# A change to a kernel

A Trainium2 kernel in raw Bass. Each change is traced through the code before it is run; then its result is given, and at the end why.

## The inputs

From the reference program:

~~~python
D_MODEL = 2048
BATCH = 1
SEQ = 256
DEPTH = 2
HEAD_DIM = 64
A_Q_HEADS = D_MODEL // (2 * HEAD_DIM)
A_KV_HEADS = 2
A_WINDOW = 128
B_HEADS = D_MODEL // (2 * HEAD_DIM)
C_HEADS = D_MODEL // HEAD_DIM
C_PAIRS = ((128, 1), (512, 4), (2048, 16))
BLOCK = 128
D_FF = ((8 * D_MODEL // 3 + 255) // 256) * 256
N_EVEN = (DEPTH + 1) // 2
N_ODD = DEPTH // 2
EVEN_IN = (A_Q_HEADS + 2 * A_KV_HEADS + 3 * B_HEADS) * HEAD_DIM
EVEN_OUT = (A_Q_HEADS + B_HEADS) * HEAD_DIM
ODD_IN = 3 * C_HEADS * HEAD_DIM
ODD_OUT = C_HEADS * HEAD_DIM
RMS_EPS = 1e-6
kernel_name = 'hybrid_swa_sink_stickbreak_dilated'
_drawn_inputs = setup_inputs
def setup_inputs(seed: int = 0) -> dict:
    key = jax.random.key(seed)
    ks = jax.random.split(key, 15)
    def normal(k, shape, scale):
        return jax.random.normal(k, shape, jnp.float32) * scale
    out_scale = (2.0 * DEPTH) ** -0.5
    return {
        'x': normal(ks[0], (BATCH, SEQ, D_MODEL), 1.0),
        'attn_norm': 1.0 + normal(ks[1], (DEPTH, D_MODEL), 0.1),
        'ffn_norm': 1.0 + normal(ks[2], (DEPTH, D_MODEL), 0.1),
        'even_w_in': normal(ks[3], (N_EVEN, D_MODEL, EVEN_IN), D_MODEL ** -0.5),
        'even_q_norm': 1.0 + normal(ks[4], (N_EVEN, HEAD_DIM), 0.1),
        'even_k_norm': 1.0 + normal(ks[5], (N_EVEN, HEAD_DIM), 0.1),
        'even_sinks': normal(ks[6], (N_EVEN, A_Q_HEADS), 0.5),
        'even_w_out': normal(ks[7], (N_EVEN, EVEN_OUT, D_MODEL), EVEN_OUT ** -0.5 * out_scale),
        'odd_w_in': normal(ks[8], (N_ODD, D_MODEL, ODD_IN), D_MODEL ** -0.5),
        'odd_q_norm': 1.0 + normal(ks[9], (N_ODD, HEAD_DIM), 0.1),
        'odd_k_norm': 1.0 + normal(ks[10], (N_ODD, HEAD_DIM), 0.1),
        'odd_w_out': normal(ks[11], (N_ODD, ODD_OUT, D_MODEL), ODD_OUT ** -0.5 * out_scale),
        'ffn_w_gate': normal(ks[12], (DEPTH, D_MODEL, D_FF), D_MODEL ** -0.5),
        'ffn_w_up': normal(ks[13], (DEPTH, D_MODEL, D_FF), D_MODEL ** -0.5),
        'ffn_w_down': normal(ks[14], (DEPTH, D_FF, D_MODEL), D_FF ** -0.5 * out_scale),
    }
def setup_inputs(seed=0):
    import zlib
    import numpy as np
    out = dict(_drawn_inputs(seed))
    spreads = {}
    factors = {'even_q_norm': 6.21,
     'even_k_norm': 5.646,
     'even_sinks': 23.683,
     'odd_q_norm': 4.162,
     'odd_k_norm': 4.096}
    for name, (base, spread) in spreads.items():
        noise = np.random.default_rng([zlib.crc32(name.encode()), seed]).standard_normal(out[name].shape)
        drawn = base * np.exp(spread * noise) if base else spread * noise
        out[name] = __import__('jax').numpy.asarray(drawn.astype(out[name].dtype))
    for name, factor in factors.items():
        out[name] = (out[name] * factor).astype(out[name].dtype)
    return out
~~~

## The kernel

This version passes the check below. Parts that the changes do not touch are left out, as marked.

~~~python
from contextlib import ExitStack, contextmanager
import numpy as np
import concourse.bass as bass
from concourse import mybir
F32 = mybir.dt.float32
F32R = mybir.dt.float32r
ALU = mybir.AluOpType
ACT = mybir.ActivationFunctionType
AX_X = mybir.AxisListType.X
P = 128
HD = 64
GROUP = 8
NB = 512
CHUNK = 4 * NB
HALF = CHUNK // 2
RAW = 4
SPLIT = 4
AHEAD = 3
EPS = 1e-6
NEG = -1e30
PLAIN_Q, PLAIN_K = -1, -2
S384 = 3 * P
PAIRS = GROUP // 2
FOUR = (0, 1, 2, 3)
GROUPS_A = ((4, 7, 10, 13, 16, 19, 22, 25, 28, 31, 34), (0, 1, 2, 3, None, 4, 5, 6, 7))
FIRST_B = ((38, 41, 44, 47, 50, 53), FOUR)
SLOTS24 = ((1, 5, 9, 13, 17, 21), FOUR)
class Count:
    def __init__(self):
        self.c, self.per, self.i = 0, 0, None
    def past(self, n):
        return self.i is not None or self.c >= n
    def value(self, more=0, unit=1):
        at = (self.c + more) * unit
        return at if self.i is None else self.i * (self.per * unit) + at
    def slot(self, ring, more=0):
        assert self.per % ring == 0
        return (self.c + more) % ring
    def turn(self, ring, more=0, plus=0, unit=1):
        at = ((self.c + more) // ring + plus) * unit
        return at if self.i is None else self.i * (self.per // ring * unit) + at
class Counts:
    def __init__(self):
        self.half = Count()
        self.chunk = Count()
        self.x = Count()
        self.xT = Count()
        self.rms = Count()
        self.norm = Count()
        self.qkT = Count()
        self.pair = Count()
        self.hT = Count()
        self.kt = Count()
        self.sets = [Count(), Count()]
    @contextmanager
    def loop(self, eng, rounds, sets=(0, 0), **per):
        known = {"half": self.half, "chunk": self.chunk, "norm": self.norm, "qkT": self.qkT, "pair": self.pair,
                 "hT": self.hT, "kt": self.kt}
        every = [(v, per.get(k, 0)) for k, v in known.items()] + list(zip(self.sets, sets))
        start = [v.c for v, _ in every]
        with eng.Fori(0, rounds) as i:
            for v, k in every:
                v.i, v.per = (i, k) if k else (None, 0)
            yield i
            for (v, k), c in zip(every, start):
                assert v.c == c + k, (v.c, c, k)
                v.i, v.c, v.per = None, c + rounds * k, 0
def steps_at(slots, k, kind):
    at, pairs = slots
    out = []
    for i, t in enumerate(at):
        qk, mid, pv = (pairs[v] if 0 <= v < len(pairs) else None for v in (i, i - 1, i - 2))
        gone = sum(v is not None for v in pairs[:max(i - 2, 0)])
        if t == k:
            last = [("qk", qk, gone), ("hi", pv, gone)]
            out += [("mid", mid, gone), ("pv", pv, gone)] + (last if kind == "stick" else last[::-1])
        if t + 1 == k:
            out += [("scale", qk, gone), ("lo", pv, gone)]
    return [step for step in out if step[1] is not None]
def make_constants(n_a, n_c):
# ... lines 81 to 88 left out
    parts = {
# ... lines 90 to 96 left out
        "slopes": np.tile(np.concatenate([2.0 ** (-8.0 * np.arange(1, n_a + 1) / n_a),
# ... lines 98 to 102 left out
def decoder_kernel(nc, widths, x_in, attn_norm, ffn_norm, even_w_in, even_q_norm, even_k_norm, even_sinks,
                   even_w_out, odd_w_in, odd_q_norm, odd_k_norm, odd_w_out, w_gate, w_up, w_down,
                   consts, c_mask_in, out):
    _, SEQ, D = x_in.shape
    FF = w_gate.shape[2]
    MT = SEQ // P
    KT = D // P
    JB = D // NB
    FB = FF // NB
    FK = FF // P
    NA = even_sinks.shape[1]
    NC = D // HD
    CG = NC // GROUP
    assert MT == 2 and KT == 16 and JB == 4 and NA == 2 * GROUP and FF % NB == 0
    AQ, AK = NA * HD, 2 * HD
# ... lines 118 to 121 left out
    BIG = ("minus_dist", "a_mask", "b_keep", "b_mask", "tri", "ones")
    CONSTS = len(widths) - 1 - len(BIG) + 8 + 1
    HALVES = 4 + 8 * 8 + 2 * 4 * 8 + 3 * CG * 8 + 2 * (2 * FB * 8 + FK * 2)
    BQ = AQ + 2 * AK
    with ExitStack() as ctx:
        def sb(name, shape, dt, stack=ctx):
            return stack.enter_context(nc.sbuf_tensor(name, shape, dt))
        def sem(name):
            return ctx.enter_context(nc.semaphore(name))
# ... lines 131 to 137 left out
        with ExitStack() as s1:
            stage_hi = sb("stage_hi", [P, 4, SEQ], F32R, s1)
            stage_lo = sb("stage_lo", [P, 4, SEQ], F32R, s1)
            hT = sb("hT", [P, FK, SEQ], F32, s1)
            silu_g = sb("silu_g", [P, MT, NB], F32, s1)
            hid = sb("hid", [P, MT, NB], F32, s1)
        oT_hi = sb("oT_hi", [P, KT, SEQ], F32R)
        oT_lo = sb("oT_lo", [P, KT, SEQ], F32R)
        q_nat = sb("q_nat", [P, MT, NB], F32)
        k_nat = sb("k_nat", [P, MT, NB], F32)
        v_nat = sb("v_nat", [P, MT, NB], F32)
        qT = sb("qT", [P, 4, SEQ], F32)
        kT = sb("kT", [P, 4, SEQ], F32)
        sq = sb("sq", [P, MT, NB], F32)
        s_buf = sb("s_buf", [P, 2, S384], F32)
        p_buf = sb("p_buf", [P, 2, S384], F32)
        t_buf = sb("t_buf", [P, 2, S384], F32)
        c = {n: sb(n, [P, w], F32) for n, w in widths.items()}
        ident = c["ident"]
        gains = sb("gains", [P, 2 * 2 * KT], F32)
        qk_gain = sb("qk_gain", [P, 4], F32)
        sinks = sb("sinks", [P, NA], F32)
        sumsq = sb("sumsq", [P, MT, JB], F32)
        msq = sb("msq", [P, MT], F32)
# ... lines 162 to 169 left out
        acc = [ctx.enter_context(nc.psum_tensor(f"acc{i}", [P, NB], F32)) for i in range(4)]
        work_all = ctx.enter_context(nc.psum_tensor("work", [P, 4, NB], F32))
        work = [work_all[:, i, :] for i in range(4)]
# ... lines 173 to 182 left out
        acc_free = [sem(f"acc_free{i}") for i in range(2)]
# ... lines 184 to 201 left out
        pt_ready = sem("pt_ready")
        log_ready = sem("log_ready")
        mid_ready = sem("mid_ready")
        o_done = sem("o_done")
        ohi_ready = sem("ohi_ready")
        oT_ready = sem("oT_ready")
        hT_done = sem("hT_done")
        hT_ready = sem("hT_ready")
        shi_ready = sem("shi_ready")
        slo_ready = sem("slo_ready")
        abs_ready = sem("abs_ready")
        exp_ready = sem("exp_ready")
        sum_made = sem("sum_made")
# ... lines 215 to 225 left out
        def xT_banks(j, pair):
            return (work[0:2], work[2:4], acc[0:2])[j % 2 if pair is None else pair]
        def heads_view(t):
            return t.rearrange("p m (h d) -> p (m h) d", d=HD)
        k_dup = k_nat[:, 0, :].rearrange("p (m n) -> p m n", m=MT)
        def score_banks(j, kind):
            b0 = 0 if kind == "soft" else 2 * (j % 2)
            return work_all[:, b0:b0 + 2, 0:S384]
        def out_banks(j, kind):
            b0 = 2 if kind == "soft" else 2 * (j % 2)
            return work_all[:, b0:b0 + 2, S384:NB]
        def both(t):
            return t.unsqueeze(1).broadcast_to([P, 2, S384])
        def taken_out(eng, n):
            for free, taken in zip(acc_free, n.sets):
                if taken.past(1):
                    eng.wait_ge(free, taken.value())
        def walk(eng, e):
# ... lines 244 to 246 left out
            def half(**what):
                e.half(**what)
                n.half.c += 1
            def evacuate(dst, acc_set):
                e.evacuate(dst, acc_set)
                n.sets[acc_set].c += 1
            def xT(gain, j, needs=None, pair=None):
                e.xT(gain, j, needs, pair)
                n.xT.c += 1
            def norm_b(t):
                e.norm_b(t)
                n.norm.c += 1
            def qkT(src, dst, gain):
                e.qkT(src, dst, gain)
                n.qkT.c += 1
            def attend(slots, k, kind, kt0, layer_c=None, kv=None):
                for what, j, gone in steps_at(slots, k, kind):
                    e.attend(what, j, gone, kind, kt0, layer_c, kv)
                if k == slots[0][-1] + 1:
                    n.pair.c += sum(v is not None for v in slots[1])
            def block(acc_set, src=(xT_hi, xT_lo), extra=None, first=False, added=None):
                x0 = n.xT.c // JB * JB if n.xT.c % JB else n.xT.c - JB
                for k in range(8):
                    half(src=src, kts=(2 * k, 2 * k + 1), acc_set=acc_set, start=k == 0, stop=k == 7,
                         needs=(xT_ready, x0 + k // 2 + 1) if first else None, added=added)
                    if extra:
                        extra(k)
            def residual(banks):
                e.residual(banks)
                n.x.c += 1
            def down_residual(j, behind=0):
                e.down_residual(j, behind)
                n.x.c += 1
            def rms(step):
                if 0 <= step < JB:
                    e.squares(step)
                if step == JB:
                    e.rms()
                    n.rms.c += 1
# ... lines 286 to 309 left out
            def feed_forward(layer):
                x0 = n.x.c
                def with_gate(k):
                    if k == 1:
                        xT(2 + layer, 3, x0)
                    rms(k - 2)
                block(0, extra=with_gate, first=True, added=x0 - 1)
                e.gate(0)
                n.sets[0].c += 1
                block(1, added=x0)
                e.up(1)
                n.sets[1].c += 1
                def hidden(j):
                    e.hidden(j)
                    n.hT.c += 1
                def ff_block(j, extra=None):
                    block(0, extra=lambda k: hidden(j) if k == 2 else None)
                    e.gate(0)
                    n.sets[0].c += 1
                    block(1, extra=extra)
                    e.up(1)
                    n.sets[1].c += 1
                def stage(kt, slot):
                    e.stage(kt, slot)
                    n.kt.c += 1
                with n.loop(eng, FB - 2, half=16, sets=(1, 1), hT=1) as j:
                    ff_block(j)
                ff_block(FB - 2, lambda k: stage(0, 0) if k == 5 else None)
                def rows(at, tiles=4, start=False):
                    for t in range(tiles):
                        half(down=0, stage=t, start=start and t == 0)
                        if start and t == 0:
                            hidden(FB - 1)
                        stage(at + t + 1, (t + 1) % 4)
                        half(down=1, stage=t, start=start and t == 0)
                rows(0, start=True)
                with n.loop(eng, FK // 4 - 2, half=8, kt=4) as j:
                    rows(j * 4 + 4)
                rows(FK - 4, tiles=2)
                x0 = n.x.c
                stage(FK - 1, 3)
                half(down=0, stage=2, staged_since=1)
# ... lines 352 to 375 left out
            def with_a_queries(k):
                rms(k + 1)
                if k == 3:
                    e.evacuate_kv(1)
                    n.sets[1].c += 1
                if k == 4:
                    norm_a(k_dup)
                if k == 6:
                    norm_b(k_dup)
# ... lines 385 to 424 left out
            def with_queries(k):
                if k == 0:
                    down_residual(3, 1)
                if k == 1:
                    xT(1, 2, x0, pair=1)
                if k == 3:
                    xT(1, 3, x0 + 1, pair=0)
                rms(k - 2)
# ... lines 433 to 442 left out
                def at(t):
                    attend(SLOTS24, t, "soft", g * 4, slope0)
                    if t in (11, 19):
                        norm_a(q_nat if t == 11 else k_nat)
                    if t in (14, 22):
                        norm_b(q_nat if t == 14 else k_nat)
                    if t == 21:
                        qkT(q_nat, qT, 2)
# ... lines 451 to 460 left out
            feed_forward(1)
        def nothing(*args, **named):
            return None
        class Steps:
            def __init__(self, begin=nothing, first_split=nothing, half=nothing, evacuate=nothing,
                         evacuate_kv=nothing, xT=nothing, norm_a=nothing, norm_b=nothing, qkT=nothing,
                         attend=nothing, partial=nothing, residual=nothing, down_residual=nothing,
                         squares=nothing, rms=nothing, gate=nothing, up=nothing, hidden=nothing, stage=nothing):
                self.n, self.begin, self.first_split = None, begin, first_split
                self.half, self.evacuate, self.evacuate_kv, self.xT = half, evacuate, evacuate_kv, xT
                self.norm_a, self.norm_b, self.qkT, self.attend = norm_a, norm_b, qkT, attend
                self.partial, self.residual, self.down_residual = partial, residual, down_residual
                self.squares, self.rms = squares, rms
                self.gate, self.up, self.hidden, self.stage = gate, up, hidden, stage
        block = ctx.enter_context(nc.Block())
        @block.sync
        def _(sp):
            n = Counts()
            def chunk(src, tiles=None):
                if n.chunk.past(RAW):
                    sp.wait_ge(lo_ready, n.chunk.value(1 - RAW, unit=2))
                s = n.chunk.slot(RAW)
                dst = raw[:, s, :]
                if tiles:
                    dst = dst.rearrange("p (t n) -> p t n", t=tiles)
                sp.dma_start(dst, src).then_inc(raw_loaded[s], 16)
                n.chunk.c += 1
            def columns(w, cols, which=range(KT // 4)):
                wv = w.rearrange("(c t p) n -> c p t n", t=4, p=P)
                for k in which:
                    chunk(wv[k][:, :, cols], 4)
            def out_projection(w):
                for which in (range(3), [3]):
                    for j in range(JB):
                        columns(w, slice(j * NB, (j + 1) * NB), which)
            def feed_forward(layer):
                with n.loop(sp, FB, chunk=8) as j:
                    columns(w_gate[layer], bass.ds(j * NB, NB))
                    columns(w_up[layer], bass.ds(j * NB, NB))
                with n.loop(sp, FK // 4 - 1, chunk=4) as j:
                    for t in range(4):
                        chunk(w_down[layer][bass.ds(j * (4 * P) + t * P, P), :])
                for t in (FK - 4, FK - 3):
                    chunk(w_down[layer][t * P:(t + 1) * P, :])
                rest = w_down[layer][(FK - 2) * P:, :].rearrange("(t p) n -> p t n", p=P)
                for b in range(2):
                    chunk(rest[:, :, b * HALF:(b + 1) * HALF], 2)
# ... lines 508 to 538 left out
        def _(pool):
            def begin():
                for name in widths:
                    if name not in BIG and name != "ident":
                        pool.dma_start(c[name][:, :],
                                       consts[:, OFF[name]:OFF[name] + widths[name]]).then_inc(const_loaded, 16)
                for col, g in enumerate((even_q_norm, even_k_norm, odd_q_norm, odd_k_norm)):
                    for r in range(2):
                        pool.dma_start(qk_gain[r * HD:(r + 1) * HD, col:col + 1],
                                       g.rearrange("a d -> d a")).then_inc(const_loaded, 16)
                pool.dma_start(sinks[:, :], even_sinks[0:1, :].broadcast_to([P, NA])).then_inc(const_loaded, 16)
                pool.wait_ge(const_loaded, 16 * CONSTS)
            def rms():
                pool.wait_ge(msq_ready, e.n.rms.value(1))
                pool.tensor_tensor(rstd[:, :], msq[:, :], c["half"][:, 0:MT], ALU.pow).then_inc(rstd_ready, 1)
            def norm_b(t):
                pool.wait_ge(hsum_ready, e.n.norm.value(1))
                w = GROUP if t is k_dup else MT * GROUP
                pool.tensor_tensor(hrstd[:, 0:w], hsum[:, 0:w], c["half"][:, 0:w], ALU.pow).then_inc(hrstd_ready, 1)
            e = Steps(begin=begin, rms=rms, norm_b=norm_b)
            walk(pool, e)
        @block.scalar
        def _(act):
            def split(more):
                n = e.n
                if n.half.i is None and n.half.c + more >= HALVES:
                    return
                s, r = n.half.slot(SPLIT, more), n.half.slot(2 * RAW, more)
                act.wait_ge(raw_loaded[r // 2], n.half.turn(2 * RAW, more, plus=1, unit=16))
                if n.half.i is not None or n.half.c + more >= SPLIT:
                    act.wait_ge(half_used, n.half.value(more + 1 - SPLIT))
                act.activation(w_hi[:, s, :], raw[:, r // 2, (r % 2) * HALF:(r % 2 + 1) * HALF],
                               ACT.Copy).then_inc(hi_ready, 1)
            def begin():
                for r, g in ((0, attn_norm), (2 * KT, ffn_norm)):
                    act.dma_start(s_buf[r:r + 2 * KT, 0, 0:P],
                                  g.rearrange("l (t p) -> (l t) p", p=P)).then_inc(gain_loaded, 16)
                act.preload_act_table_set("natural_log_exp_and_others")
                act.wait_ge(gainT_done, 1)
                act.activation(gains[:, :], work[3][:, 0:4 * KT], ACT.Copy).then_inc(gains_ready, 1)
                act.wait_ge(gains_ready, 1)
            def evacuate(dst, acc_set):
                n = e.n
                act.wait_ge(half_used, n.half.value())
                act.wait_ge(rstd_ready, n.rms.value())
                if dst is v_nat:
                    act.wait_ge(o_done, n.pair.value())
                elif n.qkT.past(1):
                    act.wait_ge(qkT_done, n.qkT.value())
                for m in range(MT):
                    last = act.activation(dst[:, m, :], acc[2 * acc_set + m][:, :], ACT.Copy, scale=rstd[:, m:m + 1])
                last.then_inc(acc_free[acc_set], 1)
            def evacuate_kv(acc_set):
                act.wait_ge(half_used, e.n.half.value())
                act.wait_ge(rstd_ready, 1)
                for m in range(MT):
                    for g in range(2):
                        for r in range(2):
                            act.activation(k_dup[:, m, (2 * g + r) * HD:(2 * g + r + 1) * HD],
                                           acc[2 * acc_set + m][:, g * HD:(g + 1) * HD], ACT.Copy,
                                           scale=rstd[:, m:m + 1])
                    last = act.activation(v_nat[:, m, 0:AK], acc[2 * acc_set + m][:, AK:2 * AK], ACT.Copy,
                                          scale=rstd[:, m:m + 1])
                last.then_inc(acc_free[acc_set], 1)
            def xT_high(gain, j, needs, pair):
                act.wait_ge(xT_done, e.n.xT.value(1))
                for t in range(4):
                    kt = 4 * j + t
                    last = act.activation(xT_hi[:, kt, :],
                                          xT_banks(j, pair)[t // 2][:, (t % 2) * SEQ:(t % 2 + 1) * SEQ],
                                          ACT.Copy, scale=gains[:, gain * KT + kt:gain * KT + kt + 1])
                last.then_inc(xhi_ready, 1)
            def squares(j):
                n = e.n
                if n.rms.c == 0:
# ... lines 614 to 616 left out
                if n.rms.c or j:
                    act.wait_ge(sumsq_ready, n.rms.c * JB + j)
                for m in range(MT):
                    waste = (t_buf, p_buf)[m][:, :, :].rearrange("p a b -> p (a b)")[:, 0:NB]
                    last = act.activation(waste, x[:, m, j * NB:(j + 1) * NB], ACT.Square,
                                          accum_out=sumsq[:, m, j:j + 1])
                last.then_inc(sumsq_ready, 1)
            def qkT(src, dst, gain):
                act.wait_ge(qkT_done, e.n.qkT.value(1))
                if e.n.qkT.c == 0 and e.n.qkT.i is None:
                    act.wait_ge(qgain_made, 1)
                banks = work[2:4] if dst is kT else work[0:2]
                if src is k_dup:
                    banks = banks[0:1]
                scale = {PLAIN_Q: HD ** -0.5, PLAIN_K: 1.0}[gain] if gain < 0 else qk_gain[:, gain:gain + 1]
                for b, bank in enumerate(banks):
                    last = act.activation(dst[:, 2 * b:2 * b + 2, :].rearrange("p a b -> p (a b)"), bank[:, :],
                                          ACT.Copy, scale=scale)
                last.then_inc(qkT_ready, 1)
            def attend(what, j, gone, kind, kt0, slope, kv):
                n = e.n
                pair = n.pair.value(j + 1)
                before = n.pair.value(j) if n.pair.past(1) or j else None
                if what == "hi":
                    act.wait_ge(o_done, pair)
                    dst = oT_hi[:, bass.ds(kt0 + j, 1), :].rearrange("p a (m q) -> p (a m) q", m=MT)
                    act.activation(dst, out_banks(j, kind), ACT.Copy).then_inc(ohi_ready, 1)
                if (what, kind) == ("mid", "soft"):
                    act.wait_ge(mid_done, pair)
                    if before is not None:
                        act.wait_ge(o_done, before)
                    act.activation(t_buf[:, :, :], work_all[:, 2:4, 0:S384], ACT.Copy).then_inc(pt_ready, 1)
                if (what, kind) == ("mid", "stick"):
                    act.wait_ge(s_ready, pair)
                    act.activation(p_buf[:, :, :], p_buf[:, :, :], ACT.Exp).then_inc(pt_ready, 1)
                if (what, kind) == ("qk", "soft"):
                    act.wait_ge(s_ready, pair)
                    if before is not None:
                        act.wait_ge(mid_done, before)
                    for b in range(2):
                        for m, (lo, hi) in enumerate(((0, P), (P, S384))):
                            last = act.activation(p_buf[:, b, lo:hi], s_buf[:, b, lo:hi], ACT.Exp,
                                                  bias=nmax[:, b, m:m + 1], accum_out=den[:, b, m:m + 1])
                        if kv is not None:
                            at = slope + 2 * j + b
                            last = act.activation(sink_e[:, b, :], nmax[:, b, :], ACT.Exp, bias=sinks[:, at:at + 1])
                    last.then_inc(p_made, 1)
                if (what, kind) == ("qk", "stick"):
                    act.wait_ge(s_done, pair)
                    act.wait_ge(mid_ready, before)
                    k = pair - NA // 2
                    act.activation(s_buf[:, :, :], score_banks(j, kind), ACT.Abs).then_inc(abs_ready, 1)
                    act.wait_ge(abs_ready, k)
                    act.activation(s_buf[:, :, :], s_buf[:, :, :], ACT.Exp, scale=-1.0).then_inc(exp_ready, 1)
                    act.wait_ge(exp_ready, k)
                    act.activation(s_buf[:, :, :], s_buf[:, :, :], ACT.Ln, bias=1.0).then_inc(log_ready, 1)
            def gate(acc_set):
                n = e.n
                act.wait_ge(half_used, n.half.value())
                act.wait_ge(rstd_ready, n.rms.value())
                if n.sets[1].past(1):
                    act.wait_ge(acc_free[1], n.sets[1].value())
                for m in range(MT):
                    last = act.activation(silu_g[:, m, :], acc[2 * acc_set + m][:, :], ACT.Silu,
                                          scale=rstd[:, m:m + 1])
                last.then_inc(acc_free[acc_set], 1)
            def hidden(j):
                act.wait_ge(hT_done, e.n.hT.value(1))
                for b in range(2):
                    last = act.activation(hT[:, bass.ds(j * 4 + 2 * b, 2), :].rearrange("p a b -> p (a b)"),
                                          work[2 + b][:, :], ACT.Copy)
                last.then_inc(hT_ready, 1)
            def stage(kt, t):
                n = e.n
                act.wait_ge(hT_ready, n.hT.value())
                if n.kt.past(4):
                    act.wait_ge(half_used, n.half.value(-4))
                act.activation(stage_hi[:, t, :], hT[:, bass.ds(kt, 1), :].rearrange("p a b -> p (a b)"),
                               ACT.Copy).then_inc(shi_ready, 1)
            e = Steps(begin=begin, first_split=split, half=lambda **w: split(AHEAD), evacuate=evacuate,
                      evacuate_kv=evacuate_kv, xT=xT_high, squares=squares, qkT=qkT, attend=attend,
                      gate=gate, hidden=hidden, stage=stage)
            walk(act, e)
        @block.vector
        def _(dve):
            def split(more):
                n = e.n
                if n.half.i is None and n.half.c + more >= HALVES:
                    return
                s, r = n.half.slot(SPLIT, more), n.half.slot(2 * RAW, more)
                dve.wait_ge(hi_ready, n.half.value(more + 1))
                dve.tensor_tensor(w_lo[:, s, :], raw[:, r // 2, (r % 2) * HALF:(r % 2 + 1) * HALF],
                                  w_hi[:, s, :].bitcast(F32), ALU.subtract).then_inc(lo_ready, 1)
            def first_split(k):
                if k < AHEAD - 1:
                    split(k)
            def evacuate_kv(acc_set):
                dve.wait_ge(const_loaded, 16 * CONSTS)
                for col in (0, 2):
                    last = dve.tensor_scalar(qk_gain[:, col:col + 1], qk_gain[:, col:col + 1], HD ** -0.5, None,
                                             ALU.mult)
                last.then_inc(qgain_made, 1)
            def xT_low(gain, j, needs, pair):
                dve.wait_ge(xhi_ready, e.n.xT.value(1))
                for t in range(4):
                    kt = 4 * j + t
                    last = dve.scalar_tensor_tensor(
                        out=xT_lo[:, kt, :], in0=xT_banks(j, pair)[t // 2][:, (t % 2) * SEQ:(t % 2 + 1) * SEQ],
                        scalar=gains[:, gain * KT + kt:gain * KT + kt + 1], in1=xT_hi[:, kt, :].bitcast(F32),
                        op0=ALU.mult, op1=ALU.subtract)
                last.then_inc(xT_ready, 1)
            def rms():
                k = e.n.rms.value(1)
                dve.wait_ge(sumsq_ready, k * JB)
                dve.tensor_reduce(msq[:, :], sumsq[:, :, :], AX_X, ALU.add).then_inc(sum_made, 1)
                dve.wait_ge(sum_made, k)
                dve.tensor_scalar(msq[:, :], msq[:, :], 1.0 / D, EPS, ALU.mult, ALU.add).then_inc(msq_ready, 1)
            def norm_a(t):
                k = e.n.norm.value(1)
                v = heads_view(t)
                w = v.shape[1]
                sqv = sq[:, :, :].rearrange("p m n -> p (m n)")[:, 0:w * HD].rearrange("p (h d) -> p h d", d=HD)
                taken_out(dve, e.n)
                dve.tensor_tensor(sqv, v, v, ALU.mult).then_inc(sq_made, 1)
                dve.wait_ge(sq_made, k)
                dve.tensor_reduce(hsum[:, 0:w], sqv, AX_X, ALU.add).then_inc(hsum_made, 1)
                dve.wait_ge(hsum_made, k)
                dve.tensor_scalar(hsum[:, 0:w], hsum[:, 0:w], 1.0 / HD, EPS, ALU.mult, ALU.add).then_inc(hsum_ready, 1)
            def norm_b(t):
                v = heads_view(t)
                w = v.shape[1]
                dve.wait_ge(hrstd_ready, e.n.norm.value(1))
                dve.tensor_tensor(v, v, hrstd[:, 0:w].unsqueeze(2).broadcast_to([P, w, HD]),
                                  ALU.mult).then_inc(normed, 1)
            def attend(what, j, gone, kind, kt0, slope, kv):
                n = e.n
                pair = n.pair.value(j + 1)
# ... lines 754 to 772 left out
                        last = dve.scalar_tensor_tensor(out=s_buf[:, b, :], in0=c["minus_dist"][:, :],
                                                        scalar=c["slopes"][:, at], in1=work[b][:, 0:S384],
                                                        op0=ALU.mult, op1=ALU.add)
# ... lines 776 to 817 left out
            def partial(banks, j):
                n = e.n
                dve.wait_ge(half_used, n.half.value())
                dve.wait_ge(sumsq_ready, n.rms.value(unit=JB))
                for m in range(MT):
                    xs = x[:, m, j * NB:(j + 1) * NB]
                    last = dve.tensor_tensor(xs, banks[m][:, :], xs, ALU.add)
                last.then_inc(acc_free[j % 2], 1)
            def residual(banks):
                n = e.n
                j = n.x.c % JB
                dve.wait_ge(half_used, n.half.value())
                for s in range(2):
                    dve.wait_ge(acc_free[s], n.sets[s].value())
                for m in range(MT):
                    xs = x[:, m, j * NB:(j + 1) * NB]
                    last = dve.tensor_tensor(xs, banks[m][:, :], xs, ALU.add)
                last.then_inc(x_ready, 1)
            def down_residual(j, behind):
                n = e.n
                final = n.x.c >= 3 * JB
                halves = n.x.c // (2 * JB) * 2 + j // 2
                dve.wait_ge(sumsq_ready, n.rms.value(unit=JB))
                for m in range(MT):
                    at = MT * (j % 2) + m
# ... lines 843 to 851 left out
                    last.then_inc(x_ready, 1)
            def up(acc_set):
                n = e.n
                dve.wait_ge(half_used, n.half.value())
                dve.wait_ge(acc_free[0], n.sets[0].value())
                if n.hT.past(1):
                    dve.wait_ge(hT_done, n.hT.value())
                for m in range(MT):
                    last = dve.scalar_tensor_tensor(out=hid[:, m, :], in0=acc[2 * acc_set + m][:, :],
                                                    scalar=rstd[:, m:m + 1], in1=silu_g[:, m, :],
                                                    op0=ALU.mult, op1=ALU.mult)
                last.then_inc(acc_free[acc_set], 1)
            def stage(kt, t):
                dve.wait_ge(shi_ready, e.n.kt.value(1))
                dve.tensor_tensor(stage_lo[:, t, :], hT[:, bass.ds(kt, 1), :].rearrange("p a b -> p (a b)"),
                                  stage_hi[:, t, :].bitcast(F32), ALU.subtract).then_inc(slo_ready, 1)
            e = Steps(first_split=first_split, half=lambda **w: split(AHEAD - 1), evacuate_kv=evacuate_kv, xT=xT_low,
                      rms=rms, norm_a=norm_a, norm_b=norm_b, attend=attend, partial=partial,
                      residual=residual, down_residual=down_residual, up=up, stage=stage)
            walk(dve, e)
        @block.tensor
        def _(pe):
            def begin():
                pe.wait_ge(gain_loaded, 16 * 3)
                pe.transpose(work[3][:, 0:4 * KT], s_buf[0:4 * KT, 0, 0:P],
                             ident[0:4 * KT, 0:4 * KT]).then_inc(gainT_done, 1)
            def three(out_ps, x_hi, x_lo, wh, wl, start, stop):
                pe.matmul(out_ps, x_hi, wh, start=start, stop=False)
                pe.matmul(out_ps, x_hi, wl, start=False, stop=False)
                return pe.matmul(out_ps, x_lo, wh, start=False, stop=stop)
            def half(src=None, kts=None, acc_set=None, start=False, stop=False, width=NB, needs=None,
                     added=None, down=None, stage=None, staged_since=0):
                n = e.n
                s = n.half.slot(SPLIT)
                pe.wait_ge(lo_ready, n.half.value(1))
                if down is None:
                    if start and n.sets[acc_set].past(1):
                        pe.wait_ge(acc_free[acc_set], n.sets[acc_set].value())
                    if start and added is not None:
                        pe.wait_ge(x_ready, added)
                    if needs is not None:
                        pe.wait_ge(*needs)
                    for a, kt in enumerate(kts):
                        wh, wl = (w[:, s, a * width:(a + 1) * width] for w in (w_hi, w_lo))
                        for m in range(MT):
                            rows = slice(m * P, (m + 1) * P)
                            last = three(acc[2 * acc_set + m][:, 0:width], src[0][:, kt, rows], src[1][:, kt, rows],
                                         wh, wl, start and a == 0, stop and a == len(kts) - 1)
                else:
                    if down == 0:
                        pe.wait_ge(slo_ready, n.kt.value(-staged_since))
                    if start:
                        pe.wait_ge(acc_free[down], n.sets[down].value())
                    for b in (1, 0) if start else (0, 1):
                        if start and (down, b) == (1, 0):
                            pe.wait_ge(hT_ready, n.hT.value())
                        wh, wl = (w[:, s, b * NB:(b + 1) * NB] for w in (w_hi, w_lo))
                        for m in range(MT):
                            rows = slice(m * P, (m + 1) * P)
                            last = three(down_bank[2 * down + b][m][:, :], stage_hi[:, stage, rows],
                                         stage_lo[:, stage, rows], wh, wl, start, stop)
                            if stop and (b, m) != (1, MT - 1):
                                last.then_inc(sums_done, 1)
                last.then_inc(half_used, 1)
            def four_by_two(src, banks, tiles=4):
                for t in range(tiles):
                    for m in range(MT):
                        at = (t % 2) * SEQ + m * P
                        last = pe.transpose(banks[t // 2][:, at:at + P], src(m, t), ident[:, :])
                return last
            def xT(gain, j, needs, pair):
                n = e.n
                if needs is None:
                    pe.wait_ge(x_loaded[j], 32)
                else:
                    pe.wait_ge(x_ready, needs)
                if n.xT.c >= 2:
                    pe.wait_ge(xT_ready, n.xT.c - 1)
                if n.xT.c == 1:
                    pe.wait_ge(gains_ready, 1)
                four_by_two(lambda m, t: x[:, m, (4 * j + t) * P:(4 * j + t + 1) * P],
                            xT_banks(j, pair)).then_inc(xT_done, 1)
            def qkT(src, dst, gain):
                n = e.n
                if gain < 0:
                    taken_out(pe, n)
                else:
                    pe.wait_ge(normed, n.norm.value())
                if dst is kT and n.pair.past(1):
                    pe.wait_ge(oT_ready, n.pair.value())
                banks = work[2:4] if dst is kT else work[0:2]
                four_by_two(lambda m, t: src[:, m, t * P:(t + 1) * P], banks,
                            2 if src is k_dup else 4).then_inc(qkT_done, 1)
            def hidden(j):
                n = e.n
                pe.wait_ge(acc_free[1], n.sets[1].value())
                if n.hT.past(1):
                    pe.wait_ge(hT_ready, n.hT.value())
                four_by_two(lambda m, t: hid[:, m, t * P:(t + 1) * P], work[2:4]).then_inc(hT_done, 1)
            def attend(what, j, gone, kind, kt0, slope, kv):
                n = e.n
                pair = n.pair.value(j + 1)
                rows = [slice(b * HD, (b + 1) * HD) for b in range(2)]
                if what == "pv":
                    pe.wait_ge(pt_ready, pair)
                    if n.pair.past(1) or j:
                        pe.wait_ge(oT_ready, n.pair.value(j))
                    pt, o = t_buf if kind == "soft" else p_buf, out_banks(j, kind)
                    for k, m, first, stop in ((0, 1, True, False), (0, 0, True, True), (1, 1, False, True)):
                        for b in range(2):
                            h = 2 * (j % 4) + b if kv is None else j // 4
                            last = pe.matmul(o[rows[b], m, :], v_nat[:, k, h * HD:(h + 1) * HD],
                                             pt[:, b, (k + m) * P:(k + m + 1) * P], start=first, stop=stop)
                    last.then_inc(o_done, 1)
                if (what, kind) == ("mid", "soft"):
                    pe.wait_ge(mid_ready, pair)
                    if n.pair.past(1) or j:
                        pe.wait_ge(pt_ready, n.pair.value(j))
                    if n.pair.past(1) or gone:
                        pe.wait_ge(oT_ready, n.pair.value(gone))
                    for b in range(2):
                        for k in range(3):
                            last = pe.transpose(work[2 + b][:, k * P:(k + 1) * P], p_buf[:, b, k * P:(k + 1) * P],
                                                ident[:, :])
                    last.then_inc(mid_done, 1)
                if (what, kind) == ("mid", "stick"):
                    pe.wait_ge(mid_ready, pair)
                    pe.wait_ge(oT_ready, n.pair.value(gone))
                    banks = score_banks(j, kind)
                    for b in range(2):
                        pe.matmul(banks[:, b, :], c["tri"][:, :], t_buf[:, b, :], start=False, stop=False,
                                  skip_group_check=True)
                        last = pe.matmul(banks[:, b, P:SEQ], c["ones"][:, :], t_buf[:, b, SEQ:S384], start=False,
                                         stop=True, skip_group_check=True)
                    last.then_inc(mid_done, 1)
                if what == "qk" and j % PAIRS == 0:
                    pe.wait_ge(qkT_ready, n.qkT.value())
                    taken_out(pe, n)
                if (what, kind) == ("qk", "soft"):
                    key = j if kv is None else j // 4
                    for m, (lo, hi) in ((1, (P, S384)), (0, (0, P))):
                        for b in range(2):
                            last = pe.matmul(work[b][:, lo:hi], qT[rows[b], j % 4, m * P:(m + 1) * P],
                                             kT[rows[b], key, 0:hi - lo], start=True, stop=True)
                    last.then_inc(s_done, 1)
                if (what, kind) == ("qk", "stick"):
                    banks = score_banks(j, kind)
                    for b in range(2):
                        pe.matmul(banks[:, b, 0:SEQ], kT[rows[b], j, 0:P], qT[rows[b], j, :], start=True, stop=False,
                                  skip_group_check=True)
                    for b in range(2):
                        last = pe.matmul(banks[:, b, SEQ:S384], kT[rows[b], j, P:SEQ], qT[rows[b], j, P:SEQ],
                                         start=False, stop=False, skip_group_check=True)
                    last.then_inc(s_done, 1)
            e = Steps(begin=begin, half=half, xT=xT, qkT=qkT, hidden=hidden, attend=attend)
            walk(pe, e)
_INS = ['x', 'attn_norm', 'ffn_norm', 'even_w_in', 'even_q_norm', 'even_k_norm', 'even_sinks', 'even_w_out',
        'odd_w_in', 'odd_q_norm', 'odd_k_norm', 'odd_w_out', 'ffn_w_gate', 'ffn_w_up', 'ffn_w_down']
def kernel(**inputs):
    import numpy as _np
    import concourse.bacc as _bacc
# ... lines 1013 to 1017 left out
    for name, a in [(name, inputs[name]) for name in _INS] + [('consts', consts), ('c_mask', c_mask)]:
        a = _np.ascontiguousarray(a)
        arrays[f"in_{name}_dram"] = a
        args.append(nc.dram_tensor(f"in_{name}_dram", a.shape, _mybir.dt.from_np(a.dtype), kind="ExternalInput").ap())
    args.append(nc.dram_tensor("out_0_dram", inputs['x'].shape, _mybir.dt.float32, kind="ExternalOutput").ap())
# ... lines 1023 to 1026 left out
~~~

## The check

Each version is built for the chip and then run in the instruction-level simulator with its race detector on. The run must end, and the outputs must be finite and agree with the reference within bounds. A version can fail by a data race, a semaphore race, a deadlock, NaN or inf, wrong values, a read of memory that it has not written, or a refusal by the build. The simulator fills memory that was never written with NaN and refuses most reads of bytes that still belong to an earlier tile.

## Change 1, to the kernel above

~~~diff
--- before.py
+++ after.py
@@ -4,6 +4,7 @@
 from concourse import mybir
 F32 = mybir.dt.float32
 F32R = mybir.dt.float32r
+U16 = mybir.dt.uint16
 ALU = mybir.AluOpType
 ACT = mybir.ActivationFunctionType
 AX_X = mybir.AxisListType.X
@@ -141,6 +142,8 @@
             hT = sb("hT", [P, FK, SEQ], F32, s1)
             silu_g = sb("silu_g", [P, MT, NB], F32, s1)
             hid = sb("hid", [P, MT, NB], F32, s1)
+            words = sb("words", [P, 2, MT, NB], U16, s1)
+            wordsT = sb("wordsT", [P, 2, 4, SEQ], U16, s1)
         oT_hi = sb("oT_hi", [P, KT, SEQ], F32R)
         oT_lo = sb("oT_lo", [P, KT, SEQ], F32R)
         q_nat = sb("q_nat", [P, MT, NB], F32)
@@ -205,7 +208,8 @@
         o_done = sem("o_done")
         ohi_ready = sem("ohi_ready")
         oT_ready = sem("oT_ready")
-        hT_done = sem("hT_done")
+        words_ready = sem("words_ready")
+        wordsT_loaded = sem("wordsT_loaded")
         hT_ready = sem("hT_ready")
         shi_ready = sem("shi_ready")
         slo_ready = sem("slo_ready")
@@ -319,11 +323,16 @@
                 block(1, added=x0)
                 e.up(1)
                 n.sets[1].c += 1
-                def hidden(j):
-                    e.hidden(j)
-                    n.hT.c += 1
+                def hidden(j, k):
+                    if k == 1:
+                        e.hidden_words()
+                    if k == 3:
+                        e.hidden_turn()
+                    if k == 7:
+                        e.hidden(j)
+                        n.hT.c += 1
                 def ff_block(j, extra=None):
-                    block(0, extra=lambda k: hidden(j) if k == 2 else None)
+                    block(0, extra=lambda k: hidden(j, k))
                     e.gate(0)
                     n.sets[0].c += 1
                     block(1, extra=extra)
@@ -338,10 +347,12 @@
                 def rows(at, tiles=4, start=False):
                     for t in range(tiles):
                         half(down=0, stage=t, start=start and t == 0)
-                        if start and t == 0:
-                            hidden(FB - 1)
+                        if start:
+                            hidden(FB - 1, 2 * t)
                         stage(at + t + 1, (t + 1) % 4)
                         half(down=1, stage=t, start=start and t == 0)
+                        if start:
+                            hidden(FB - 1, 2 * t + 1)
                 rows(0, start=True)
                 with n.loop(eng, FK // 4 - 2, half=8, kt=4) as j:
                     rows(j * 4 + 4)
@@ -465,13 +476,15 @@
             def __init__(self, begin=nothing, first_split=nothing, half=nothing, evacuate=nothing,
                          evacuate_kv=nothing, xT=nothing, norm_a=nothing, norm_b=nothing, qkT=nothing,
                          attend=nothing, partial=nothing, residual=nothing, down_residual=nothing,
-                         squares=nothing, rms=nothing, gate=nothing, up=nothing, hidden=nothing, stage=nothing):
+                         squares=nothing, rms=nothing, gate=nothing, up=nothing, hidden_words=nothing,
+                         hidden_turn=nothing, hidden=nothing, stage=nothing):
                 self.n, self.begin, self.first_split = None, begin, first_split
                 self.half, self.evacuate, self.evacuate_kv, self.xT = half, evacuate, evacuate_kv, xT
                 self.norm_a, self.norm_b, self.qkT, self.attend = norm_a, norm_b, qkT, attend
                 self.partial, self.residual, self.down_residual = partial, residual, down_residual
                 self.squares, self.rms = squares, rms
                 self.gate, self.up, self.hidden, self.stage = gate, up, hidden, stage
+                self.hidden_words, self.hidden_turn = hidden_words, hidden_turn
         block = ctx.enter_context(nc.Block())
         @block.sync
         def _(sp):
@@ -680,12 +693,15 @@
                     last = act.activation(silu_g[:, m, :], acc[2 * acc_set + m][:, :], ACT.Silu,
                                           scale=rstd[:, m:m + 1])
                 last.then_inc(acc_free[acc_set], 1)
-            def hidden(j):
-                act.wait_ge(hT_done, e.n.hT.value(1))
-                for b in range(2):
-                    last = act.activation(hT[:, bass.ds(j * 4 + 2 * b, 2), :].rearrange("p a b -> p (a b)"),
-                                          work[2 + b][:, :], ACT.Copy)
-                last.then_inc(hT_ready, 1)
+            def hidden_turn():
+                n = e.n
+                act.wait_ge(words_ready, n.hT.value(1))
+                if n.hT.past(1):
+                    act.wait_ge(hT_ready, n.hT.value())
+                for w in range(2):
+                    for m in range(MT):
+                        act.dma_start_transpose(wordsT[:, w, :, m * P:(m + 1) * P],
+                                                words[:, w, m, :]).then_inc(wordsT_loaded, 16)
             def stage(kt, t):
                 n = e.n
                 act.wait_ge(hT_ready, n.hT.value())
@@ -695,7 +711,7 @@
                                ACT.Copy).then_inc(shi_ready, 1)
             e = Steps(begin=begin, first_split=split, half=lambda **w: split(AHEAD), evacuate=evacuate,
                       evacuate_kv=evacuate_kv, xT=xT_high, squares=squares, qkT=qkT, attend=attend,
-                      gate=gate, hidden=hidden, stage=stage)
+                      gate=gate, hidden_turn=hidden_turn, stage=stage)
             walk(act, e)
         @block.vector
         def _(dve):
@@ -855,19 +871,37 @@
                 dve.wait_ge(half_used, n.half.value())
                 dve.wait_ge(acc_free[0], n.sets[0].value())
                 if n.hT.past(1):
-                    dve.wait_ge(hT_done, n.hT.value())
+                    dve.wait_ge(words_ready, n.hT.value())
                 for m in range(MT):
                     last = dve.scalar_tensor_tensor(out=hid[:, m, :], in0=acc[2 * acc_set + m][:, :],
                                                     scalar=rstd[:, m:m + 1], in1=silu_g[:, m, :],
                                                     op0=ALU.mult, op1=ALU.mult)
                 last.then_inc(acc_free[acc_set], 1)
+            def hidden_words():
+                n = e.n
+                dve.wait_ge(acc_free[1], n.sets[1].value())
+                if n.hT.past(1):
+                    dve.wait_ge(wordsT_loaded, n.hT.value(unit=4 * 16))
+                pairs = hid[:, :, :].rearrange("p m n -> p (m n)").bitcast(U16).rearrange("p (n w) -> p n w", w=2)
+                for w in range(2):
+                    last = dve.tensor_copy(words[:, w, :, :].rearrange("p m n -> p (m n)"), pairs[:, :, w])
+                last.then_inc(words_ready, 1)
+            def hidden(j):
+                n = e.n
+                dve.wait_ge(wordsT_loaded, n.hT.value(1, unit=4 * 16))
+                pairs = hT[:, bass.ds(j * 4, 4), :].rearrange("p a q -> p (a q)").bitcast(U16)
+                for w in range(2):
+                    last = dve.tensor_copy(pairs.rearrange("p (n w) -> p n w", w=2)[:, :, w],
+                                           wordsT[:, w, :, :].rearrange("p a q -> p (a q)"))
+                last.then_inc(hT_ready, 1)
             def stage(kt, t):
                 dve.wait_ge(shi_ready, e.n.kt.value(1))
                 dve.tensor_tensor(stage_lo[:, t, :], hT[:, bass.ds(kt, 1), :].rearrange("p a b -> p (a b)"),
                                   stage_hi[:, t, :].bitcast(F32), ALU.subtract).then_inc(slo_ready, 1)
             e = Steps(first_split=first_split, half=lambda **w: split(AHEAD - 1), evacuate_kv=evacuate_kv, xT=xT_low,
                       rms=rms, norm_a=norm_a, norm_b=norm_b, attend=attend, partial=partial,
-                      residual=residual, down_residual=down_residual, up=up, stage=stage)
+                      residual=residual, down_residual=down_residual, up=up, hidden_words=hidden_words,
+                      hidden=hidden, stage=stage)
             walk(dve, e)
         @block.tensor
         def _(pe):
@@ -902,9 +936,7 @@
                         pe.wait_ge(slo_ready, n.kt.value(-staged_since))
                     if start:
                         pe.wait_ge(acc_free[down], n.sets[down].value())
-                    for b in (1, 0) if start else (0, 1):
-                        if start and (down, b) == (1, 0):
-                            pe.wait_ge(hT_ready, n.hT.value())
+                    for b in range(2):
                         wh, wl = (w[:, s, b * NB:(b + 1) * NB] for w in (w_hi, w_lo))
                         for m in range(MT):
                             rows = slice(m * P, (m + 1) * P)
@@ -942,12 +974,6 @@
                 banks = work[2:4] if dst is kT else work[0:2]
                 four_by_two(lambda m, t: src[:, m, t * P:(t + 1) * P], banks,
                             2 if src is k_dup else 4).then_inc(qkT_done, 1)
-            def hidden(j):
-                n = e.n
-                pe.wait_ge(acc_free[1], n.sets[1].value())
-                if n.hT.past(1):
-                    pe.wait_ge(hT_ready, n.hT.value())
-                four_by_two(lambda m, t: hid[:, m, t * P:(t + 1) * P], work[2:4]).then_inc(hT_done, 1)
             def attend(what, j, gone, kind, kt0, slope, kv):
                 n = e.n
                 pair = n.pair.value(j + 1)
@@ -1003,7 +1029,7 @@
                         last = pe.matmul(banks[:, b, SEQ:S384], kT[rows[b], j, P:SEQ], qT[rows[b], j, P:SEQ],
                                          start=False, stop=False, skip_group_check=True)
                     last.then_inc(s_done, 1)
-            e = Steps(begin=begin, half=half, xT=xT, qkT=qkT, hidden=hidden, attend=attend)
+            e = Steps(begin=begin, half=half, xT=xT, qkT=qkT, attend=attend)
             walk(pe, e)
 _INS = ['x', 'attn_norm', 'ffn_norm', 'even_w_in', 'even_q_norm', 'even_k_norm', 'even_sinks', 'even_w_out',
         'odd_w_in', 'odd_q_norm', 'odd_k_norm', 'odd_w_out', 'ffn_w_gate', 'ffn_w_up', 'ffn_w_down']
~~~

### Trace

1. Inventory of the hunks.
- Adds `U16`.
- Adds `words` [P,2,2,512] and `wordsT` [P,2,4,256], both uint16, in the scoped stack `s1`.
- `hT_done` is replaced by `words_ready` and `wordsT_loaded`.
- `hidden` becomes three steps at k = 1, 3 and 7. `rows(start=True)` spreads them over its eight halves.
- `Steps` gains `hidden_words` and `hidden_turn`.
- ACT: the PSUM evacuation becomes four `dma_start_transpose` calls.
- DVE: `up` waits on `words_ready`. `hidden_words` splits `hid` into 16-bit halves and `hidden` merges them into `hT`.
- PE: the `hidden` transposes into `work[2:4]` go, with their waits. The (1,0) bank order and its `hT_ready` wait in `half` also go.

2. Counts. FF = 5632, FB = 11, FK = 44. Per layer, `hidden` runs 9 times in the loop, once for FB-2 and once in `rows`, so 11. In `rows`, t=0 gives k 0,1 (words), t=1 gives 2,3 (turn), t=3 gives 6,7 (merge). `n.hT.c` rises only at k=7. All three steps of one block therefore see the same `n.hT.c`.

3. Can the shared DMA semaphore be met early? Four transposes add 16 each. `hidden` waits `n.hT.value(1, unit=4 * 16)`: 64 on the first trip, 384 on the sixth, 1408 at the end of layer 1. The next four are issued only after `act.wait_ge(hT_ready, n.hT.value())`, and `hT_ready` rises after the 64 were awaited. Only one batch of four is in flight and its whole sum is awaited. Closed.

4. Buffer reuse. `hid` is rewritten by `up` after `words_ready >= n.hT.value()`. `words` is rewritten after `wordsT_loaded >= 64*n`, when the DMAs reading it have landed. `wordsT` is rewritten after `hT_ready`. The read of `hid` waits on `acc_free[1]`, raised by `up`. The tail of `hT` waits on the full 64. On layer 0's first trip the loop waits before rewriting `words` and `wordsT` are for 0, met at once.

5. Is there a cycle? ACT's turn needs DVE's k=1 step, which needs `up` of the previous block. DVE's k=7 step needs ACT's k=3 step. PE needs neither until `stage`. `stage(0,0)` for FB-2 waits `hT_ready` 10, reached by the hidden of j = 9, at index 8+1 plus the loop offset: hiddens are numbered 0 to 9 by then, ten increments. No cycle.

6. Removed PE waits. The old `hT_ready` wait guarded `work[2:4]`, which ACT read. Nothing in `hidden` touches `work` now. The last earlier readers of those banks are `xT_high` and `xT_low`, whose completion (`xT_ready`) is awaited before the first gate matmul. Closed.

7. Operands. DMA transposes issued from ACT are HWDGE, 2-byte, SBUF destination, 128 partitions, with 512- or 256-byte aligned offsets. That fits the constraints in the Trainium skill's DMA page. All transposes are on one stream. uint16 through VectorE's fp32 is exact below 2^24. The 3-D destination [128,4,128] for a [128,512] source holds the right element count; the skill does not say how the builder orders it.

8. Where do the new buffers lie? `s1` closes before `oT_hi` is allocated, so later tensors reuse its bytes. Without that overlay the total would not fit: the resident `x`, `xT`, `raw`, `w` buffers take about 114,688 B by their uses, and both regions add 61,440 + 66,560 plus constants, above 208 KiB.
Offsets from the start of `s1`:
- `stage_hi` 0, `stage_lo` 4096, `hT` 8192 to 53,248 (44*256*4), `silu_g` to 57,344, `hid` to 61,440.
- New: `words` 2*2*512*2 = 4096, to 65,536. `wordsT` 2*4*256*2 = 4096, to 69,632.
The later region:
- `oT_hi` to 16,384, `oT_lo` to 32,768, `q_nat`, `k_nat`, `v_nat` to 45,056, `qT`, `kT` to 53,248, `sq` to 57,344.
- `s_buf` 3072 to 60,416, `p_buf` to 63,488, `t_buf` to 66,560.
- Then `c = {n: sb(n, [P, w], F32) for n, w in widths.items()}` starts at 66,560.

9. Does the old layout stay clear of the constants? It ended at 61,440, inside `p_buf`, which is attention scratch. The new one ends at 69,632, so `wordsT` covers the first 3072 bytes of the constants on every partition.

10. `words` over `p_buf` and `t_buf`: `squares` uses these as `waste` during `with_gate`. Those writes finish (`sumsq_ready`, then `rstd_ready`) before `up`, hence before `hidden_words`. After the down projection, ACT has waited `hT_ready` for the last block, so `words` is dead. This overlap closes.

11. Which constants are hit? The order in `parts` is left out. Seven lines precede `"slopes"`, matching the six `BIG` names and `ident`. Constants are loaded once at the start as printed. After layer 0's feed-forward the kernel still reads `ident` (`four_by_two`) and `c["minus_dist"]` in the soft attention of layer 1, since `slopes` holds entries for `n_c` as well. A leading `ident` (512 B) or `minus_dist` (1536 B) falls within 3072 bytes. Only an order with both further back would escape. If the unseen SP lines reload a mask into an overlapped tile during the feed-forward, it could also be unordered with the transposes; that is not visible.

12. What values land there? `wordsT[:, 0]` spans 65,536 to 67,584, so 66,560 to 67,584 receives low halves of fp32 products, two to a word. Their bits are nearly random. About one word in 256 has exponent 255. With 256 words on 128 partitions that gives over a hundred NaN or inf patterns, and many near 1e38. Read as `ident`, they are an operand of every `x` transpose. Read as `minus_dist`, they enter the scores directly and Exp afterwards.

13. Are the overwrites ordered? The transposes are awaited by DVE through `wordsT_loaded`, and layer 1 follows through `hT_ready` and the chain to `x_ready`. The reads are therefore ordered after the writes, so on the printed lines the effect is bad data, not a race.

14. Weighing. The handshake of the new pipeline holds. The size of the `s1` region is what breaks: the transposed words overwrite live constants before layer 1 on every schedule. The likeliest first symptom is NaN or inf in layer 1, with plain wrong values if only harmless patterns are read, and a race with an unseen mask load as a smaller possibility.

Verdict before the run: it produces NaN or inf (chance of passing: 13 in 100).

### Result

The version read memory that it had not written, or went out of bounds.

~~~text
RuntimeError: Attempt to read data for sbuf tensor minus_dist (id: 31) accessed memory that's potentially conflicting with
  - wordsT (line 129, 
~~~

## Trying a fix

Steps 8, 9 and 11 found it: `wordsT` ends 3072 bytes past the start of the constants, and `minus_dist` is the tensor whose read the message refuses. A repair can bring `s1` under 66,560 bytes. `silu_g`, idle between `up` and the next `gate`, can hold `wordsT` without more space.

~~~diff
--- before.py
+++ after.py
@@ -144,5 +144,6 @@
             hid = sb("hid", [P, MT, NB], F32, s1)
             words = sb("words", [P, 2, MT, NB], U16, s1)
-            wordsT = sb("wordsT", [P, 2, 4, SEQ], U16, s1)
+            wordsT = silu_g[:, :, :].rearrange("p m n -> p (m n)").bitcast(U16).rearrange(
+                "p (w a q) -> p w a q", w=2, a=4)
         oT_hi = sb("oT_hi", [P, KT, SEQ], F32R)
         oT_lo = sb("oT_lo", [P, KT, SEQ], F32R)
@@ -690,4 +691,6 @@
                 if n.sets[1].past(1):
                     act.wait_ge(acc_free[1], n.sets[1].value())
+                if n.hT.past(1):
+                    act.wait_ge(hT_ready, n.hT.value())
                 for m in range(MT):
                     last = act.activation(silu_g[:, m, :], acc[2 * acc_set + m][:, :], ACT.Silu,
~~~

`s1` now ends at 65,536, below the constants. `words_ready` follows `up`'s read of `silu_g`, so the transposes may write there; `gate` waits for the merge through `hT_ready`. That merge needs only ACT's earlier k = 3 step, so no cycle appears. The remaining risks are the order in which `dma_start_transpose` fills its 3-D destination, which the first fault could have hidden, and its acceptance of the bitcast view. Chance of passing: 80 in 100.

The patched version passed the check.

The run confirms that moving `wordsT` into `silu_g` cures the overlap; the patched version was not run on a chip. It does not test the new `hT_ready` wait alone. That wait is needed because the bytes are shared, and it gives up `gate` overlapping the merge. The forecast's "needs only ACT's earlier k = 3 step" is false: DVE reaches the merge after its own `hi_ready` waits too. A separate `wordsT`, allocated where no live tensor shares its bytes, would also remove the overlap if its 4,096 bytes fit; the printed lines do not settle that.

## Why change 1 failed

The rule comes from the code: tensors allocated after `s1` closes reuse its bytes, so it must end before the first tensor that has to stay live. Before the change it ended inside `p_buf`, which is attention scratch.

A chip would be harmed too: the code writes hidden words over distances that are still needed, giving bad scores (not run).

The trace in hindsight. The verdict named NaN or inf, but the overlap in steps 8, 9 and 11 was the fault. They decided the case.

Step 14 is false: "likeliest first symptom is NaN or inf in layer 1". The checker refused the read of `minus_dist` before any value counted.

Step 5 is false where it says "PE needs neither until `stage`": every half on PE awaits `lo_ready`, and DVE makes the later splits only after its k = 1 and k = 7 steps in program order. No cycle follows from that.

Step 6 is false: "awaited before the first gate matmul". `with_gate` issues `xT(2 + layer, 3, x0)` at k == 1, and the half at k == 6 is the first to await the fourth `xT_ready`.

Step 11 is false where it says "Constants are loaded once at the start as printed": the printed Pool `begin` skips `ident` and every name in `BIG`, `minus_dist` among them. It also guessed at the order of `parts` from left-out lines; the result settles that `minus_dist` is overlapped. `ident` is read earlier in layer 1 without a complaint, so it likely lies outside. The possible race with an unseen load did not appear, and the patched version passed with no second fault.

To carry over. When buffers are added to a scoped stack whose bytes later tensors reuse, add up both regions in bytes and check that the scoped one still ends before the first tensor that must stay live.
